# A change to a kernel

A Trainium2 kernel in raw Bass. Each change is traced through the code before it is run; then its result is given, and at the end why.

## The inputs

From the reference program:

~~~python
D_MODEL = 2048
BATCH = 1
SEQ = 256
DEPTH = 1
EPS = 1e-6
N_BRANCH = 3
BRANCH_WIDTH = D_MODEL // 4
SGU_GROUPS = 8
SGU_GROUP_DIM = BRANCH_WIDTH // SGU_GROUPS
SGU_CHUNK = 128
MOBA_HEADS = 8
MOBA_HEAD_DIM = BRANCH_WIDTH // MOBA_HEADS
MOBA_BLOCK = 256
MOBA_TOPK = 3
MOBA_QBLOCK = 64
POOL_WINDOWS = (2, 4, 8, 16)
POOL_GROUPS = 4
POOL_GROUP_DIM = BRANCH_WIDTH // POOL_GROUPS
IN_SPLIT_POINTS = tuple(BRANCH_WIDTH * i for i in range(1, 7))
IN_WIDTH = 6 * BRANCH_WIDTH + N_BRANCH * D_MODEL
D_FF = 11 * D_MODEL // 4
CONV_WIDTH = 3
N_MOD = 6
_first_inputs = first_inputs
_narrow_inputs = first_inputs
N_META = 16
MLA_HEADS = 16
Q_LORA = 512
KV_LORA = 512
QK_NOPE = 128
QK_ROPE = 64
V_HEAD = 128
ROPE_THETA = 10000.0
Q_BLOCK = 128
SSM_WIDTH = 1024
SSM_GROUP = 16
SSM_GROUPS = SSM_WIDTH // SSM_GROUP
SSM_STATE = 64
DT_MIN = 1e-3
DT_MAX = 1e-1
N_BRANCH_2 = 2
D_FF_2 = -(-8 * D_MODEL // (3 * 256)) * 256
OFF_Q = Q_LORA
OFF_KV = OFF_Q + KV_LORA
def setup_inputs(seed=0):
    out = dict(first_inputs(seed))
    for name, value in second_inputs(seed + 1).items():
        if name != "x":
            out[name + "_2"] = value
    return out
def setup_inputs(seed=0):
    import zlib
    import numpy as np
    out = dict(_drawn_inputs(seed))
    spreads = {}
    factors = {'meta_tokens_2': 8.0,
     'norm_mix_2': 8.0,
     'w_in_2': 4.114,
     'norm_q_2': 8.0,
     'w_q_up_2': 8.0,
     'norm_kv_2': 8.0,
     'w_kv_up_2': 7.282,
     'w_attn_proj_2': 7.275,
     'ssm_lambda_re_2': 64.0,
     'ssm_lambda_im_2': 64.0,
     'ssm_log_step_2': 64.0,
     'ssm_b_re_2': 64.0,
     'ssm_b_im_2': 64.0,
     'ssm_c_re_2': 64.0,
     'ssm_c_im_2': 64.0,
     'ssm_d_2': 5.05,
     'w_glu_val_2': 4.436,
     'w_glu_gate_2': 8.0,
     'w_out_2': 3.797,
     'norm_ffn_2': 64.0,
     'norm_final_2': 7.662}
    for name, (base, spread) in spreads.items():
        noise = np.random.default_rng([zlib.crc32(name.encode()), seed]).standard_normal(out[name].shape)
        drawn = base * np.exp(spread * noise) if base else spread * noise
        out[name] = __import__('jax').numpy.asarray(drawn.astype(out[name].dtype))
    for name, factor in factors.items():
        out[name] = (out[name] * factor).astype(out[name].dtype)
    return out
~~~

## The kernel

This version passes the check below. Parts that the changes do not touch are left out, as marked.

~~~python
from contextlib import ExitStack, contextmanager
import numpy as np
import concourse.bass as bass
from concourse import mybir
F32 = mybir.dt.float32
F32R = mybir.dt.float32r
ALU = mybir.AluOpType
ACT = mybir.ActivationFunctionType
AX = mybir.AxisListType
P = 128
D = 2048
KD = D // P
S = 256
TT = S // P
META = 16
L = S + META
LP = 320
C = 512
GK = 4
BW = 512
NMOD = 6
FF = 5632
KF = FF // P
FC = FF // 256
EPS = 1e-6
HEADS1, DH1 = 8, 64
HEADS2, NOPE, ROPE = 16, 128, 64
# ... lines 28 to 32 left out
KS = SSM // P
NST = 32
CH4 = 4
NCH = L // CH4
MCH = META // CH4
OCH = S // CH4
# ... lines 39 to 41 left out
TWO_PI = float(2 * np.pi)
CH_OUT1 = 18 + 12
CH_DOWN1 = 18 + 12 + 4 + FC
SSQ_LAT = 4
# ... lines 46 to 51 stand in the diff
           "p4", "p5", "mod4", "p6", "p7", "qk2", "mod_rows1", "mod5", "p8", "p9", "p10", "p11", "qk3", "mod6",
           "p12", "p13", "mod7", "p14", "p15", "mod8"]
N_EARLY = 8
SIDE = [N_EARLY + round(i * 62 / 35) for i in range(36)]
R1 = {n: 8 + i for i, n in enumerate(ROUNDS1)}
R_MERGE = 8 + len(ROUNDS1)
CH_GATES2 = 18 + 12 + 4 + FC + 4 + 4
DOWN_TILES = [4] * 8 + [3] * 4
G_IN1, G_MERGE, G_OUT1, G_UP, G_DOWN = 72, 12, 16, 88, 48
# ... lines 61 to 66 left out
class Tally:
# ... lines 68 to 77 left out
    def on_bank(self, b):
        if self.i is None:
            return (self.base + self.k + 1 - b) // 2
        return self.i * (self.per // 2) + (self.base + self.k + 1 - b) // 2
    def early(self, n):
        return self.i is None and self.base + self.k < n
    def add(self, n=1):
        self.k += n
# ... lines 86 to 101 left out
        self.eng, self.sem, self.t = eng, sem, Tally()
# ... lines 103 to 106 left out
def block_program(nc, a, out):
    with ExitStack() as ctx:
# ... lines 109 to 115 left out
        def sem(name):
            if name not in sems:
                sems[name] = ctx.enter_context(nc.semaphore(name))
            return sems[name]
# ... lines 120 to 124 left out
        def small(name, shape, dt=F32):
            t = at(name, shape, pos[0], dt)
            pos[0] += (int(np.prod(shape[1:])) * 4 + 31) // 32 * 32 / K
            return t
        ident = small("ident", [P, P])
        brow = small("bias_rows", [P, 2, C])
        wconv = small("conv_taps", [P, FC, 4, 4])
        mcol = small("mod_cols", [P, (NMOD - 2) * D // P])
        ones = small("ones", [P, 1])
        cond = small("cond", [P, KD])
        ssq = small("sumsq", [P, 8])
        rstd = small("rstd", [P, 8])
        mhalf = small("minus_half", [P, 8])
        sgub = small("sgu_b", [P, 8])
# ... lines 139 to 144 stand in the diff
        U = 86.75
        assert pos[0] <= U - 2 * B64, pos
        def u(name, shape, kb, dt=F32):
            return at(name, shape, U + kb, dt)
        ada1 = [u(f"ada1_{j}", [P, GK, C], 104 + 8 * j) for j in range(2)]
        macc1 = [u(f"mod_sum1_{j}", [P, C], 96 + 2 * j) for j in range(2)]
        ada2 = [u(f"ada2_{j}", [P, GK, C], 16 + 8 * j) for j in range(2)]
        macc2 = [u(f"mod_sum2_{j}", [P, C], 48 + 2 * j) for j in range(3)]
        ada3 = [u("ada3_0", [P, GK, C], 68), u("ada3_1", [P, GK, C], 112)]
# ... lines 154 to 162 left out
        xT = u("xT", [P, KD, S], 72)
# ... lines 164 to 184 left out
        sums1 = u("sums1", [P, TT, 4], 72.25)
        modt2 = u("mod_tmp2", [P, 2, S], 74)
        h2T = [u("h2T_hi", [P, KD, S], -B64, F32R), u("h2T_lo", [P, KD, S], 16 - B64, F32R)]
        hid = [u("hid_hi", [P, KF, S], 32, F32R), u("hid_lo", [P, KF, S], 76, F32R)]
        y2 = u("y2", [P, TT, D], 0)
        rowA3, rowB3 = u("rowA3", [P, D], 16), u("rowB3", [P, D], 24)
        n2 = u("n2", [P, TT, D], 0)
# ... lines 192 to 197 stand in the diff
        krw = u("kr_w", [P, KD, ROPE], 80)
        krwh = u("kr_w_hi", [P, KD, ROPE], 84, F32R)
        krwl = u("kr_w_lo", [P, KD, ROPE], 88, F32R)
        grow2 = u("g_rows2", [P, 2, LAT], 25)
# ... lines 202 to 204 left out
        kvT = [u("kvT_hi", [P, 4, LP], 106.25, F32R)[:, :, LP - L:], u("kvT_lo", [P, 4, LP], 111.25, F32R)[:, :, LP - L:]]
# ... lines 206 to 208 left out
        uT = u("uT", [P, KS, CH4, NCH], 84.25)
# ... lines 210 to 251 left out
        tp = [ctx.enter_context(nc.psum_tensor(f"tp{i}", [P, C], F32)) for i in range(2)]
# ... lines 253 to 255 left out
        ada_used, hi_made, lo_made, pe_used = sem("ada_used"), sem("hi_made"), sem("lo_made"), sem("pe_used")
# ... lines 257 to 259 left out
        acc_free = sem("acc_free")
        g1_saved = [sem("g1_saved0"), sem("g1_saved1")]
        tp_full, tp_hi = sem("tp_full"), sem("tp_hi")
        tp_free = [sem("tp_free0"), sem("tp_free1")]
        vt = brow[:].rearrange("p a b -> p (a b)")[:, 0:8 * NCH].rearrange("p (r q c) -> p r q c", r=2, q=4)
        sqj = brow[:, 0]
        gcol, gmix = mcol[:, 0:KD], mcol[:, KD:2 * KD]
        wflat = wconv[:].rearrange("p a b c -> p (a b c)")
        metaT = wflat[:, 0:KD * META].rearrange("p (k s) -> p k s", s=META)
        sums2 = wflat[:, 256:264].rearrange("p (t c) -> p t c", c=4)
# ... lines 270 to 274 left out
        def cols(t, n, w=C):
            return t[:, :, n * w:(n + 1) * w]
        def bank(n):
            return acc[n % 2]
        @block.sync
        def _(sp):
            def load(slot, src):
                sp.dma_start(raw[:, slot].rearrange("p k c -> p (k c)"), src).then_inc(raw_in[slot], 16)
            def row(t, g):
                return t[bass.ds(g, 1)].rearrange("g p n -> (g p) n")
            def load_ada(dst, slot, src):
                sp.dma_start(dst[slot][:].rearrange("p k c -> p (k c)"), src).then_inc(ada_in[slot], 16)
            def first(p):
                n, h = divmod(p, 2)
                src = a["ada_stream"][h * 4 * GK + n]
# ... lines 290 to 293 left out
                else:
                    if n >= 4:
                        sp.wait_ge(ada_used, n - 3)
                    sp.dma_start(adaf[n % 4][:].rearrange("p k c -> p (k c)"), src).then_inc(first_in[n % 4], 16)
            def early(s):
                if s >= 4:
                    sp.wait_ge(pe_used, s - 3)
# ... lines 301 to 309 left out
            for s in range(4, G_IN1):
                sp.wait_ge(pe_used, s + 1)
# ... lines 312 to 364 left out
            for n in range(8):
                for s in range(4):
                    one(g_lat + 16 + 4 * n + s)
                if n == 0:
                    sp.wait_ge(sem("u_out"), 32)
                    sp.wait_ge(sem("latT"), 1)
                    for k in range(CH4):
                        for q in range(4):
                            sp.dma_start(U2[k * 32:(k + 1) * 32].rearrange("p (j q) c -> p j q c", q=4)[:, :, q],
                                         a["u_dram"][q * 32:(q + 1) * 32, :, CH4 - 1 - k]).then_inc(sem("u_in"), 16)
                sp.wait_ge(sem("g_act"), n + 1)
                sp.dma_start(a["g_dram"][n], gst[n % 2][:]).then_inc(sem("g_saved"), 16)
# ... lines 377 to 415 left out
        def _(pool):
# ... lines 417 to 419 left out
            def fetch(name, dst, src):
                pool.dma_start(dst, src).then_inc(sem("ld_" + name), 16)
            def bc(row):
                return row.partition_broadcast(P)
            def rsqrt_mean(width, parts):
                pool.wait_ge(sem("ssq"), norms.n + 1)
# ... lines 426 to 430 left out
                pool.sem_inc(sem("rstd"), 1)
# ... lines 432 to 449 left out
            pool.wait_ge(tp_full, 8)
# ... lines 451 to 459 left out
            for n in range(2, 4 * 3 + BRANCH):
                pool.wait_ge(acc_free, n - 1)
# ... lines 462 to 465 left out
            def save_mod(count, src, n0, n1):
                pool.wait_ge(sem("mod_rows"), count)
                pool.dma_start(a["mod_dram"][n0:n1].rearrange("a (b p) -> (a b) p", p=P), src).then_inc(sem("mod_saved"), 16)
            def gate_back(i):
# ... lines 470 to 474 left out
                else:
                    pool.wait_ge(sem("pooledT"), 2)
                    pool.wait_ge(tp_full, R1["sgu1"] + 1)
# ... lines 478 to 484 left out
            def rsqrt_chunks(so_far):
                q = ssq[:].rearrange("p (t c) -> p t c", c=4)
                pool.wait_ge(sem("ysq"), so_far + 2)
                chain(g.tensor_tensor(rstd[:, 0:2], q[:, :, 0], q[:, :, 1], ALU.add))
                pool.wait_ge(sem("ysq"), so_far + 3)
                chain(g.tensor_tensor(rstd[:, 0:2], rstd[:, 0:2], q[:, :, 2], ALU.add))
                pool.wait_ge(sem("ysq"), so_far + 4)
                chain(g.tensor_tensor(rstd[:, 0:2], rstd[:, 0:2], q[:, :, 3], ALU.add))
                chain(g.tensor_scalar(rstd[:, 0:2], rstd[:, 0:2], 1.0 / D, EPS, ALU.mult, ALU.add))
                chain(g.tensor_tensor(rstd[:, 0:2], rstd[:, 0:2], mhalf[:, 0:2], ALU.pow))
                pool.sem_inc(sem("rstd"), 1)
            pool.wait_ge(sem("mgT"), 1)
# ... lines 497 to 505 stand in the diff
                    chain(g.tensor_tensor(o, o, mhalf[:, 0:2], ALU.pow))
# ... lines 507 to 516 stand in the diff
                    pool.wait_ge(sem("sums"), 4 * n - 3 + c)
# ... lines 518 to 524 stand in the diff
            pool.wait_ge(sem("sums"), 4)
            pool.wait_ge(sem("x_normed"), 4)
            pool.dma_start(a["x_dram"], x[:]).then_inc(sem("x_saved"), 16)
            save_mod(2, modr3[:], 3, 4)
            pool.wait_ge(sem("mod_saved"), 32)
            fetch("rows4", rowA3[:], bc(mod[5]))
            fetch("rows4", rowB3[:], bc(a["g_post_ffn"]))
            fetch("cols", gmix, a["norm_mix"])
# ... lines 533 to 536 left out
            pool.wait_ge(sem("ssq"), norms.n + 1)
            norms.add()
            mr = rstd[:META, 4:5]
            chain(g.tensor_tensor(mr, rsum[:META, 0:1], rsum[:META, 1:2], ALU.add))
            chain(g.tensor_tensor(mr, mr, rsum[:META, 2:3], ALU.add))
            chain(g.tensor_tensor(mr, mr, rsum[:META, 3:4], ALU.add))
# ... lines 543 to 549 stand in the diff
            pool.dma_start(a["x_dram"], x[:]).then_inc(sem("x_saved"), 16)
            pool.wait_ge(sem("in2_lo"), 1)
# ... lines 552 to 558 stand in the diff
            rsqrt_mean(LAT, [(P, 3, 5), (META, 5, 6)])
            fetch("mask2", mask2[:], a["mask2"])
            pool.wait_ge(sem("latT"), 1)
            fetch("ssm_w", braw[:, 0], a["ssm_b_re"])
# ... lines 563 to 650 left out
            def table(j):
                tiles = slice(4 * j, 4 * j + 4)
# ... lines 653 to 691 left out
            fetch("cols", gcol, a["norm_ffn"])
            for n in range(8):
                if n >= 2:
                    pool.wait_ge(sem("g_used"), n - 1)
                if n == 4:
# ... lines 697 to 706 stand in the diff
            m, rounds, his = Tally(), Tally(), Tally()
            sc = nc.scalar
            def split():
                s, w = m.slot, group_width(m)
                up = 0 if m.i is None else m.i * (m.per // 4)
                act.wait_ge(raw_in[s % 4], (up + s // 4 + 1) * 16)
                sc.activation(whi[:, s % 4, :, 0:w], raw[:, s % 4, :, 0:w], ACT.Copy).then_inc(hi_made, 1)
                m.add()
            def turn_hi(dst, w=2 * S):
                act.wait_ge(tp_full, rounds.n + 1)
                sc.activation(dst, tp[rounds.slot % 2][:, 0:w], ACT.Copy).then_inc(tp_hi, 1)
# ... lines 718 to 731 left out
            squares(lambda k: x[:, k], lambda k: xflat[:, k * D:(k + 1) * D], P, (0, 1)).then_inc(sem("ssq"), 1)
            act.wait_ge(ada_used, GK)
            sc.activation(rowc[:], ms[0][:], ACT.Copy).then_inc(sem("row_copied"), 1)
            for r in range(KD // 2):
                act.wait_ge(tp_full, r + 1)
                sc.activation(xflat[:, r * C:(r + 1) * C], tp[r % 2][:], ACT.Copy).then_inc(tp_free[r % 2], 1)
            for c in range(4):
# ... lines 739 to 741 left out
                if c > 0:
                    act.wait_ge(ada_used, GK * (c + 1))
                    sc.activation(rowc[:], ms[c % 2][:], ACT.Copy).then_inc(sem("row_copied"), 1)
# ... lines 745 to 756 left out
            def gate(n):
                act.wait_ge(acc_free, BRANCH + n + 1)
                v = gs1[n % 2][:].rearrange("p t c -> p (t c)")
                sc.activation(v, v, ACT.Sigmoid).then_inc(sem("g1_act"), 1)
            def gelu(n):
                act.wait_ge(acc_free, n + 1)
                v = pg[:, n].rearrange("p t c -> p (t c)")
                sc.activation(v, v, ACT.Gelu_apprx_tanh).then_inc(sem("p_act"), 1)
            def copy_round(r, dst, w):
                act.wait_ge(tp_full, r + 1)
                sc.activation(dst, tp[r % 2][:, 0:w], ACT.Copy).then_inc(tp_free[r % 2], 1)
            def hi_round(r, dst):
                act.wait_ge(tp_full, r + 1)
                sc.activation(dst, tp[r % 2][:], ACT.Copy).then_inc(tp_hi, 1)
            def pool_out(r):
# ... lines 772 to 776 left out
                sc.activation(y3T[0][:, 2, 2 * r:2 * r + 2], yp[:, 2 * r:2 * r + 2], ACT.Copy).then_inc(sem("yp_hi"), 1)
# ... lines 778 to 783 left out
            squares(lambda k: pg[:, V_, k], lambda k: sc1[:].rearrange("p a b -> p (a b)"), P, (0, 1)).then_inc(sem("ssq"), 1)
# ... lines 785 to 802 left out
            def qk_copy(hp):
                r = R1[f"qk{hp}"]
                act.wait_ge(tp_full, r + 1)
                q = qkT[:, hp % 2].rearrange("p a b -> p (a b)")
                sc.activation(q[:, 0:S], tp[r % 2][:, 0:S], ACT.Copy, scale=SCALE1)
                sc.activation(q[:, S:2 * S], tp[r % 2][:, S:2 * S], ACT.Copy).then_inc(tp_free[r % 2], 1)
            for hp in range(4):
# ... lines 810 to 812 left out
                for n in range(4):
                    w = (n % 2 + 1) * P
                    if (hp, n) == (2, 0):
                        to(b + 4)
                        r = R1["mod_rows1"]
                        act.wait_ge(tp_full, r + 1)
                        chain(sc.activation(modr1[0:D // P], tp[r % 2][0:D // P, 0:P], ACT.Copy))
                        act.sem_inc(tp_free[r % 2], 1)
# ... lines 821 to 827 left out
                sc.activation(y3T[0][:, 1, hp], ms[1][:, 0:S], ACT.Copy).then_inc(sem("y3_hi"), 1)
# ... lines 829 to 834 left out
            def chunk_squares(y, n, ready):
                act.wait_ge(acc_free, ready)
# ... lines 837 to 839 left out
                act.sem_inc(sem("ysq"), 1)
            def square(src, dst):
                chain(sc.activation(sqj[:], src, ACT.Square, accum_out=dst))
            def bank_squares(n, ready):
                act.wait_ge(pe_used, ready)
                for t in range(TT):
                    square(bank(n)[:, t], ssq[:, t * 4 + n:t * 4 + n + 1])
                act.sem_inc(sem("ysq"), 1)
            def x_squares(sums, n, new):
                act.wait_ge(sem("x_new"), new)
                for t in range(TT):
                    square(cols(x, n)[:, t], sums[:, t, n:n + 1])
                act.sem_inc(sem("sums"), 1)
            def normed(y, n, new, root):
                act.wait_ge(sem("x_new"), new)
                act.wait_ge(sem("rstd"), root)
                for t in range(TT):
                    ins = sc.activation(cols(y, n)[:, t], cols(x, n)[:, t], ACT.Copy, scale=rstd[:, 2 + t:3 + t])
                ins.then_inc(sem("x_normed"), 1)
            def hi_mod(n):
                for k in range(2 * n, 2 * n + 2):
                    act.wait_ge(tp_full, rounds.n + 1)
                    for q in range(2):
                        kk = 2 * k + q
                        ins = sc.activation(h2T[0][:, kk], tp[rounds.slot % 2][:, q * S:(q + 1) * S], ACT.Identity,
                                            scale=scol2[:, 0, kk:kk + 1], bias=mcol[:, KD + kk:KD + kk + 1])
                    ins.then_inc(tp_hi, 1)
                    rounds.add()
            def hi_gain(dst, col, n, off=0):
                for k in range(2 * n, 2 * n + 2):
                    act.wait_ge(tp_full, rounds.n + 1)
                    for q in range(2):
                        kk = 2 * k + q
                        ins = sc.activation(dst[:, kk, off:off + S], tp[rounds.slot % 2][:, q * S:(q + 1) * S], ACT.Copy,
                                            scale=col[:, kk:kk + 1])
                    ins.then_inc(tp_hi, 1)
                    rounds.add()
            act.wait_ge(sem("ld_x"), 32)
            g0 = G_IN1 + G_MERGE
# ... lines 879 to 899 left out
            def up1(c, last=False):
                act.wait_ge(pe_used, upc.n * 4 + (G_IN1 + G_MERGE + G_OUT1 + 4))
# ... lines 902 to 915 left out
                sc.activation(hid[0][:, bass.ds(c * 2, 2), :], zc[:, 0:2], ACT.Copy).then_inc(sem("hid_hi"), 1)
# ... lines 917 to 929 left out
            g0 = G_IN1 + G_MERGE + G_OUT1 + G_UP
            def down_squares(n):
                bank_squares(n, g0 + 12 * (n + 1))
            for n in range(4):
                for q in range(12):
                    if n and q == 2:
                        down_squares(n - 1)
                    if n == 1 and q == 4:
                        act.wait_ge(sem("ld_rows4"), 48)
                        for c in range(4):
                            ins = sc.activation(sqj[:META], nmeta[:, c * C:(c + 1) * C], ACT.Square, accum_out=rsum[:META, c:c + 1])
# ... lines 941 to 968 stand in the diff
            act.wait_ge(sem("ssq"), SSQ_LAT)
            squares(lambda k: kvlat[:, k], lambda k: latsq[:], P, (3, 4), True)
            squares(lambda k: kvlat[:META, 2], lambda k: latsq[:META, :], META, (5,)).then_inc(sem("ssq"), 1)
# ... lines 972 to 987 left out
            def gates(n):
                for _ in range((1, 2)[n] if n < 2 else 4):
                    split()
# ... lines 991 to 999 stand in the diff
                    split()
                    split()
                    act.wait_ge(sem("phase"), 1)
                    sc.activation(scol[:, 7], scol[:, 7], ACT.Sin).then_inc(sem("trig"), 1)
                    sc.activation(scol[:, 8], scol[:, 8], ACT.Sin).then_inc(sem("trig"), 1)
            def turn_copy(parts):
                act.wait_ge(tp_full, rounds.n + 1)
                t = tp[rounds.slot % 2]
                for dst, np_, c0, c1 in parts:
                    ins = sc.activation(dst, t[:np_, c0:c1], ACT.Copy)
                ins.then_inc(tp_free[rounds.slot % 2], 1)
                rounds.add()
            def q_copy(j):
                act.wait_ge(sem("qn_full"), j + 1)
                sc.activation(qnT[j % 2][:].rearrange("p h s -> p (h s)"), acc[0][:, 0], ACT.Copy).then_inc(sem("qn"), 1)
            def k_copy(j):
                act.wait_ge(sem("kn_full"), j + 1)
                sc.activation(knT[j % 2][:], acc[1][:, :, 0:L], ACT.Copy).then_inc(sem("kn"), 1)
            def v_copy(j):
                act.wait_ge(sem("v_full"), j + 1)
                sc.activation(vn2[j % 2][:, 0:2], acc[0][:, 0].rearrange("p (t d) -> p t d", t=2), ACT.Copy).then_inc(sem("vn"), 1)
# ... lines 1021 to 1036 left out
            def head_copy(e):
                act.wait_ge(sem("head_out"), e + 1)
                sc.activation(attf[:, e], acc[0][:, 1, 0:S], ACT.Copy).then_inc(sem("head_free"), 1)
            def att_hi(e0, e1):
                act.wait_ge(pe_used, G_BEFORE_HEADS + (2 * KS - 1 if e1 <= 8 else 2 * KS))
                act.wait_ge(sem("head_free"), e1)
                sc.activation(attT[0][:, e0:e1], attf[:, e0:e1], ACT.Copy).then_inc(sem("att_hi"), 1)
            for j in range(KS):
# ... lines 1045 to 1075 left out
                sc.activation(ys[:, 4 * j:4 * j + 4].rearrange("p q c -> p (q c)"), acc[0][:, 1, 0:4 * OCH], ACT.Copy).then_inc(sem("y_cp"), 1)
# ... lines 1077 to 1088 left out
            sc.activation(ysT[0][:].rearrange("p j (c t) -> p j c t", t=CH4), ysn[:].rearrange("p j t c -> p j c t"),
                          ACT.Copy).then_inc(sem("ys_hi"), 1)
# ... lines 1091 to 1097 left out
            for n in range(4):
                split()
                split()
                act.wait_ge(pe_used, m.n - 2)
                sc.activation(gtmp[:, n % 2], bank(0)[:], ACT.Sigmoid).then_inc(sem("glu_sig"), 1)
# ... lines 1103 to 1108 left out
            act.wait_ge(sem("ld_cols"), 48)
# ... lines 1110 to 1140 left out
            act.wait_ge(sem("rstd"), NORMS_X3 + 1)
            sc.activation(fin[:, 1], fin[:, 1], ACT.Copy, scale=rstd[:, 1:2]).then_inc(sem("fin1"), 1)
        @block.vector
        def _(dve):
            chain = Chain(dve, sem("dve_chain"))
            m, chunks, rounds, los, norms = Tally(), Tally(), Tally(), Tally(), Tally()
            v = nc.vector
            def split():
                s, w = m.slot, group_width(m)
                dve.wait_ge(hi_made, m.n + 1)
                v.tensor_tensor(wlo[:, s % 4, :, 0:w], raw[:, s % 4, :, 0:w], whi[:, s % 4, :, 0:w].bitcast(F32),
                                ALU.subtract).then_inc(lo_made, 1)
                m.add()
# ... lines 1154 to 1180 left out
                dve.wait_ge(sem("rstd"), norms.n + 1)
# ... lines 1182 to 1387 left out
            def x_new(y, n):
                for t in range(TT):
                    ins = v.scalar_tensor_tensor(cols(x, n)[:, t], cols(y, n)[:, t], rstd[:, t:t + 1], cols(x, n)[:, t], ALU.mult, ALU.add)
                ins.then_inc(sem("x_new"), 1)
            def lo_mod(n):
                for k in range(2 * n, 2 * n + 2):
# ... lines 1394 to 1400 left out
                    dve.sem_inc(tp_free[rounds.slot % 2], 1)
                    los.add()
                    rounds.add()
            def lo_gain(lo, hi, col, n, off=0):
                for k in range(2 * n, 2 * n + 2):
# ... lines 1406 to 1410 left out
                    ins.then_inc(tp_free[rounds.slot % 2], 1)
# ... lines 1412 to 1414 left out
            for n in range(4):
                for g in range(4):
# ... lines 1417 to 1431 left out
                    if n == 3 and g == 1:
                        mod_round(44)
                        dve.wait_ge(sem("ld_cols"), 16)
                        v.scalar_tensor_tensor(scol2[:, 0], mcol[:, 2 * KD:3 * KD], 1.0, scol2[:, 1], ALU.add, ALU.mult).then_inc(sem("mod_cols"), 1)
                dve.wait_ge(sem("ysq"), n + 1)
                gained(y1, n, rowA2)
            dve.wait_ge(acc_free, chunks.n)
# ... lines 1439 to 1449 left out
            def up1(c, last=False):
# ... lines 1451 to 1460 left out
                dve.sem_inc(acc_free, 1)
# ... lines 1462 to 1485 left out
            def down_gained(n):
                dve.wait_ge(sem("ysq"), 5 + n)
                gained(y2, n, rowA3)
            for n in range(4):
                for q in range(12):
# ... lines 1491 to 1501 left out
                    if n == 0 and q == 10:
                        dve.wait_ge(tp_full, rounds.n + 1)
                        chain(v.tensor_copy(modr3[:], tp[rounds.slot % 2][0:D // P, 0:P]))
                        dve.sem_inc(tp_free[rounds.slot % 2], 1)
                        dve.sem_inc(sem("mod_rows"), 1)
                        rounds.add()
                    if n == 1 and q == 8:
                        dve.wait_ge(sem("rstd"), R_META)
                        norms.add()
                        chain(v.tensor_scalar(nmeta[:], nmeta[:], rstd[:META, 4:5], None, ALU.mult))
                        dve.sem_inc(sem("row4"), 1)
                    if n == 2 and q == 4:
                        dve.wait_ge(sem("ld_cols"), 32)
                        dve.wait_ge(tp_full, rounds.n + 1)
                        chain(v.tensor_tensor(metaT, tp[rounds.slot % 2][:, 0:KD * META].rearrange("p (k s) -> p k s", s=META),
# ... lines 1517 to 1541 stand in the diff
                x1, x2 = half_of(src, 0), half_of(src, 1)
                chain(v.tensor_tensor(tmp[0], x1, cos, ALU.mult))
                chain(v.tensor_tensor(tmp[1], x2, sin, ALU.mult))
                chain(v.tensor_tensor(tmp[2], x2, cos, ALU.mult))
                chain(v.tensor_tensor(tmp[3], x1, sin, ALU.mult))
                chain(v.tensor_tensor(half_of(dst, 0), tmp[0], tmp[1], ALU.subtract))
                chain(v.tensor_tensor(half_of(dst, 1), tmp[2], tmp[3], ALU.add))
            def half_of(t, k):
                h = ROPE // 2
# ... lines 1551 to 1569 stand in the diff
            dve.wait_ge(sem("ld_kr"), 32)
            rstd_wait()
            for t in range(TT):
                chain(scaled(qlat[:, t], qlat[:, t], t, grow2[:, 0]))
            rstd_wait()
            for t in range(TT):
                chain(scaled(kvlat[:, t], kvlat[:, t], 3 + t, grow2[:, 1]))
            chain(scaled(kvlat[:META, 2], kvlat[:META, 2], 5, grow2[:META, 1], META))
            dve.sem_inc(sem("latn"), 1)
            for n in range(2):
# ... lines 1580 to 1586 stand in the diff
                turn_lo(*(d[:, 2 * k:2 * k + 2].rearrange("p a b -> p (a b)") for d in (qlT[1], qlT[0])))
            def kv_lo(k):
                turn_lo(kvT[1][:, k], kvT[0][:, k], L)
            turn_copy([(krT[:], P, 0, L)])
# ... lines 1591 to 1668 left out
            def rotate_out(j):
# ... lines 1670 to 1674 left out
                t0, t1 = (vt[:, r, :, 0:OCH] for r in range(2))
# ... lines 1676 to 1682 left out
            def q_rotate(j):
                dve.wait_ge(pe_used, G_BEFORE_HEADS + 2 * j + 1)
                half = ROPE // 2
# ... lines 1686 to 1690 left out
            def meta_v(j):
                dve.wait_ge(pe_used, G_BEFORE_HEADS + 2 * j + 2)
                v.tensor_copy(vn2[j % 2][:META, 2], acc[0][:META, 1, 2 * P:4 * P]).then_inc(sem("vm"), 1)
            def local_nat(j):
                dve.wait_ge(tp_full, rounds.n + 1)
# ... lines 1696 to 1698 left out
                dve.sem_inc(tp_free[rounds.slot % 2], 1)
# ... lines 1700 to 1705 left out
            def scale(j, n):
# ... lines 1707 to 1760 left out
            for n in range(4):
# ... lines 1762 to 1770 left out
                dve.sem_inc(acc_free, 1)
# ... lines 1772 to 1777 left out
            for n in range(4):
                finish(2)
                dve.wait_ge(sem("glu_sig"), n + 1)
                dve.sem_inc(acc_free, 1)
# ... lines 1782 to 1786 left out
                dve.sem_inc(acc_free, 1)
# ... lines 1788 to 1795 left out
            dve.wait_ge(sem("ld_cols"), 48)
            for n in range(4):
                b = finish(3)
                tt(cols(x, n), b[:], cols(x, n), ALU.add).then_inc(acc_free, 1)
# ... lines 1800 to 1803 left out
            def gated(c, first=False):
                for q in range(4):
                    split()
# ... lines 1807 to 1813 stand in the diff
                r2 = rrow.unsqueeze(1).to_broadcast([P, 2, S])
                tt(zc[:, 2:4], b[:, 0].rearrange("p (f s) -> p f s", s=S), r2, ALU.mult).then_inc(sem("z_rms"), 1)
                dve.wait_ge(sem("z_silu"), up2.n + 1)
                chain(tt(zc[:, 0:2], zc[:, 0:2], r2, ALU.mult))
                chain(tt(zc[:, 0:2], b[:, 1].rearrange("p (f s) -> p f s", s=S), zc[:, 0:2], ALU.mult))
                dve.sem_inc(acc_free, 1)
                dve.sem_inc(sem("z_mul"), 1)
                dve.wait_ge(sem("hid_hi"), up2.n + FC + 1)
# ... lines 1822 to 1829 left out
            for n in range(4):
                if n < 3:
                    b = finish(12)
                else:
                    for _ in range(10):
                        split()
                    dve.wait_ge(pe_used, N_GROUPS)
                    b = bank(chunks.slot)
                    chunks.add()
                tt(cols(x, n), b[:], cols(x, n), ALU.add).then_inc(acc_free, 1)
                if n == 0:
                    dve.wait_ge(sem("ld_rowF"), 16)
                dve.wait_ge(acc_free, chunks.n)
# ... lines 1843 to 1845 left out
            v.tensor_scalar(fin[:, 0], fin[:, 0], rstd[:, 0:1], None, ALU.mult).then_inc(sem("fin0"), 1)
        @block.tensor
        def _(pe):
            m, chunks, rounds = Tally(), Tally(), Tally()
            mm, tr = nc.tensor.matmul, nc.tensor.transpose
            def begin_chunk():
                if not chunks.early(2):
                    pe.wait_ge(acc_free, chunks.n - 1)
# ... lines 1854 to 1859 left out
            def end_group(ins):
                ins.then_inc(pe_used, 1)
                m.add()
            def three(o, sh, sl, mh, ml, start, stop, share=False):
# ... lines 1864 to 1870 stand in the diff
                for i, n in enumerate(groups):
                    if ahead:
                        ahead(i)
                    s = begin_group()
                    if hidden and k + n == kt:
                        pe.wait_ge(sem("hid_lo"), hidden)
                    for t in range(tiles):
                        for q in range(n):
# ... lines 1879 to 1884 stand in the diff
                                        whi[:, s, q], wlo[:, s, q], k + q == 0, k + q == kt - 1)
                    k += n
                    end_group(ins)
            def cols_chunk(xT, ahead=None):
                b = begin_chunk()[:].rearrange("p a (b s) -> p (a b) s", s=S)
                for g in range(KD // GK):
                    if ahead:
                        ahead(g)
# ... lines 1893 to 1899 left out
            def turn(blocks):
                if not rounds.early(2):
                    pe.wait_ge(tp_free[rounds.slot % 2], rounds.on_bank(rounds.slot % 2))
# ... lines 1903 to 1907 left out
                ins.then_inc(tp_full, 1)
# ... lines 1909 to 1912 left out
            def turned():
                for b in range(2):
                    pe.wait_ge(tp_free[b], rounds.on_bank(b))
# ... lines 1916 to 1968 left out
            sums = Tally()
# ... lines 1970 to 1976 left out
            def copied(r):
                pe.wait_ge(tp_free[r % 2], r // 2 + 1)
            def ring(name):
                r = rounds.n
                assert R1[name] == r, (name, r)
                pe.wait_ge(tp_free[r % 2], rounds.on_bank(r % 2))
# ... lines 1983 to 1986 left out
            def mod_turn(macc):
                pe.wait_ge(mod_acc, sums.n + 1)
# ... lines 1989 to 2028 left out
            pe.wait_ge(acc_free, Z_ + 1)
# ... lines 2030 to 2037 left out
            def qk_turn(hp):
                pe.wait_ge(acc_free, K_ + 1)
# ... lines 2040 to 2056 left out
            def pv1(hp, n):
                h, qt = divmod(n, 2)
                copied(R1[f"p{4 * hp + n}"])
                if n == 0:
                    if hp:
                        pe.wait_ge(sem("y3_lo"), hp)
                    else:
                        pe.wait_ge(sem("yp_hi"), 2)
                        pe.wait_ge(acc_free, VA_ + 1)
# ... lines 2066 to 2135 left out
            def settle():
                for t in range(TT):
                    mm(ms[1][:, t * P:(t + 1) * P], ones[:].to_broadcast([P, P]), ident[:], start=True, stop=True)
            def quarter(src, n):
                r = rounds.n
# ... lines 2141 to 2151 stand in the diff
                return ahead
            def down(hid_count):
                pe.wait_ge(sem("hid_lo"), hid_count - 1)
                with engine_loop(pe, 2, (m, 24), (chunks, 2)) as i:
                    for _ in range(2):
                        rows_chunk(hid, TT, DOWN_TILES, hidden=hid_count)
            def up_pairs(n):
                with engine_loop(pe, n, (m, 8), (chunks, 2)) as i:
# ... lines 2160 to 2175 left out
            def gate2(i):
# ... lines 2177 to 2179 left out
                    pe.wait_ge(sem("mod_cols"), 3)
                    turn([(mcol[:, 48:64], 0)])
            pe.wait_ge(sem("hid_lo"), FC - 1)
            for n in range(4):
# ... lines 2184 to 2196 stand in the diff
            rows_chunk(nT, TT, [4] * 4, META, meta=ms[0], ahead=kr_turn)
            turned()
            for n in range(2):
                b = begin_chunk()
                banks = [b[:, 0, 0:L], b[:, 1, 0:L]] + [t[:, 0:L] for t in (tp, ms)[n]]
# ... lines 2202 to 2214 left out
            def lat_turns(g):
                if g == 0:
                    pe.wait_ge(acc_free, chunks.n - 2)
# ... lines 2218 to 2285 left out
            def local(j):
                pe.wait_ge(tp_free[rounds.slot % 2], rounds.on_bank(rounds.slot % 2))
# ... lines 2288 to 2291 left out
                ins.then_inc(tp_full, 1)
                rounds.add()
            def scores(j, n):
# ... lines 2295 to 2305 left out
                mm(bk[:, 0:w], qrT[j % 2][h * ROPE:(h + 1) * ROPE, qt * P:(qt + 1) * P],
                   krT[h * ROPE:(h + 1) * ROPE, 0:w], start=False, stop=True).then_inc(sem("sc_full"), 1)
# ... lines 2308 to 2343 left out
            pe.wait_ge(acc_free, chunks.n)
# ... lines 2345 to 2365 left out
            for j in range(KS):
# ... lines 2367 to 2385 left out
                r1 = p_turn(j, 1)
# ... lines 2387 to 2397 left out
                r2 = p_turn(j, 2)
# ... lines 2399 to 2409 left out
            for n in range(1, 4):
                if n > 1:
                    pe.wait_ge(acc_free, chunks.n - 1)
# ... lines 2413 to 2415 left out
            pe.wait_ge(acc_free, chunks.n)
# ... lines 2417 to 2424 left out
            for n in range(4):
                b = begin_chunk()
                for g in range(4):
# ... lines 2428 to 2434 left out
                    if g == 1 and n:
                        pe.wait_ge(acc_free, CH_OUT2 + n)
                        x_r.append(quarter(x, n - 1))
            def first_up(g):
                if g == 2:
                    pe.wait_ge(acc_free, CH_OUT2 + 4)
                    x_r.append(quarter(x, 3))
                if g == 3:
# ... lines 2443 to 2449 stand in the diff
            cols_chunk(h2T)
            up_pairs(FC // 2 - 1)
            down(2 * FC)
def kernel(**inputs):
# ... lines 2454 to 2457 left out
    def groups(w, tiles=None, width=C):
        k, n = w.shape
        tiles = tiles or [GK] * (k // (P * GK))
        res = []
        for c in range(0, n, width):
            k0 = 0
# ... lines 2464 to 2542 left out
    half = ROPE // 2
# ... lines 2544 to 2568 left out
~~~

## The check

Each version is built for the chip and then run in the instruction-level simulator with its race detector on. The run must end, and the outputs must be finite and agree with the reference within bounds. A version can fail by a data race, a semaphore race, a deadlock, NaN or inf, wrong values, a read of memory that it has not written, or a refusal by the build. The simulator fills memory that was never written with NaN and refuses most reads of bytes that still belong to an earlier tile.

## Change 1, to the kernel above

~~~diff
--- before.py
+++ after.py
@@ -46,6 +46,7 @@
 CH_DOWN2 = CH_DOWN1 + 4 + 4 + 8 + 4 + 8 + 4 + FC
 CH_OUT2 = CH_DOWN2 - FC - 4
 R_OUT1, R_META, R_DOWN1, NORMS_X3 = 3, 5, 6, 10
+R_X2 = 67
 BRANCH = 6
 V_, U_, Z_, Q_, K_, VA_ = range(BRANCH)
 ROUNDS1 = ["ws0", "ws1", "mod0", "sgu0", "sgu1", "mod1", "qk0", "mod2", "p0", "p1", "p2", "p3", "qk1", "mod3",
@@ -139,6 +140,7 @@
         pscale = small("pool_scale", [P, 4])
         nmax = small("neg_max", [P, 4])
         rsum = small("row_sum", [P, 4])
+        rx2 = small("rstd_x2", [P, 2])
         rinv = small("row_inv", [P, 4])
         ssmd = small("ssm_d", [P, KS])
         B64 = 64 / K
@@ -192,6 +194,7 @@
         nmeta = u("n_meta", [META, D], 24)
         nT = [u("nT_hi", [P, KD, LP], 32, F32R)[:, :, LP - L:], u("nT_lo", [P, KD, LP], 52, F32R)[:, :, LP - L:]]
         gst = [u(f"gate_stage{j}", [P, TT, C], 88.25 - 62 * j) for j in range(2)]
+        rall = u("r_full2", [P, L], 12)
         qlat = u("q_lat", [P, TT, LAT], 0)
         kvlat = u("kv_lat", [P, 3, LAT], 4)
         krn = u("k_rope", [P, 3, 2, ROPE], 10)
@@ -497,9 +500,9 @@
             fetch("rows2", rowA2[:], bc(mod[2]))
             fetch("rows2", rowB2[:], bc(a["g_post_mix"]))
             fetch("cols", scol2[:, 1], a["g_pre_ffn"])
-            def roots(so_far, sums, n):
+            def roots(so_far, sums, n, r2):
                 q = ssq[:].rearrange("p (t c) -> p t c", c=4)
-                r1, r2 = rstd[:, 0:2], rstd[:, 2:4]
+                r1 = rstd[:, 0:2]
                 add = lambda o, a_, b_: chain(g.tensor_tensor(o, a_, b_, ALU.add))
                 def root(o, src):
                     chain(g.tensor_scalar(o, src, 1.0 / D, EPS, ALU.mult, ALU.add))
@@ -507,10 +510,18 @@
                     pool.sem_inc(sem("rstd"), 1)
                 pool.wait_ge(sem("ysq"), so_far + 2)
                 add(r1, q[:, :, 0], q[:, :, 1])
-                for c in (2, 3):
-                    pool.wait_ge(sem("ysq"), so_far + c + 1)
-                    add(r1, r1, q[:, :, c])
-                root(r1, r1)
+                pool.wait_ge(sem("ysq"), so_far + 3)
+                add(r1, r1, q[:, :, 2])
+                if n == 1:
+                    pool.wait_ge(sem("ysq"), so_far + 4)
+                    add(r1, r1, q[:, :, 3])
+                    root(r1, r1)
+                else:
+                    chain(g.tensor_scalar(r1, r1, 1.0 / D, EPS, ALU.mult, ALU.add))
+                    pool.wait_ge(sem("ysq"), so_far + 5)
+                    chain(g.scalar_tensor_tensor(r1, q[:, :, 3], 1.0 / D, r1, ALU.mult, ALU.add))
+                    chain(g.tensor_tensor(r1, r1, mhalf[:, 0:2], ALU.pow))
+                    pool.sem_inc(sem("rstd"), 1)
                 pool.wait_ge(sem("sums"), 4 * n - 2)
                 add(r2, sums[:, :, 0], sums[:, :, 1])
                 for c in (2, 3):
@@ -518,7 +529,7 @@
                     add(r2, r2, sums[:, :, c])
                 root(r2, r2)
             pool.wait_ge(pe_used, G_IN1 + G_MERGE + 4)
-            roots(0, sums1, 1)
+            roots(0, sums1, 1, rstd[:, 2:4])
             pool.wait_ge(sem("mod_rows"), 1)
             fetch("wconv", wconv[:], a["conv"])
             pool.wait_ge(sem("x_new"), 4)
@@ -543,7 +554,7 @@
             chain(g.tensor_scalar(mr, mr, 1.0 / D, EPS, ALU.mult, ALU.add))
             chain(g.tensor_tensor(mr, mr, mhalf[:META, 0:1], ALU.pow))
             pool.sem_inc(sem("rstd"), 1)
-            roots(4, sums2, 2)
+            roots(4, sums2, 2, rx2[:])
             fetch("krw", krw[:], a["w_kr"])
             fetch("krw", rope[:], a["rope"])
             pool.wait_ge(sem("x_new"), 8)
@@ -552,7 +563,7 @@
             fetch("kr", grow2[:, 0], bc(a["norm_q"]))
             fetch("kr", grow2[:, 1], bc(a["norm_kv"]))
             pool.wait_ge(sem("x_saved"), 32)
-            pool.wait_ge(sem("x_normed"), 8)
+            pool.wait_ge(tp_full, R_X2 + 8)
             for j, name in enumerate(("lam_re", "lam_im", "log_step")):
                 fetch("ssm", scol[:, j], a[name])
             rsqrt_mean(LAT, [(P, 0, 2)])
@@ -697,10 +708,10 @@
                     pool.wait_ge(pe_used, G_BEFORE_HEADS + G_HEADS + G_PROJ)
                     fetch("xre", x[:], a["x_dram"])
                 fetch(f"gate{n % 2}", gbuf[n % 2][:], a["g_dram"][n])
-            rsqrt_chunks(8)
+            rsqrt_chunks(9)
             pool.wait_ge(pe_used, N_GROUPS - G_DOWN)
             fetch("rowF", rowF[:], bc(a["norm_final"]))
-            rsqrt_chunks(12)
+            rsqrt_chunks(13)
         @block.scalar
         def _(act):
             chain = Chain(act, sem("act_chain"))
@@ -941,28 +952,30 @@
                             chain(ins)
                         act.sem_inc(sem("ssq"), 1)
                     split()
-            bank_squares(3, g0 + G_DOWN)
+            act.wait_ge(sem("part_full"), 1)
+            square(bank(3)[:, 0], ssq[:, 3:4])
+            act.sem_inc(sem("ysq"), 1)
+            act.wait_ge(pe_used, g0 + G_DOWN)
+            square(bank(3)[:, 1], ssq[:, 7:8])
+            act.sem_inc(sem("ysq"), 1)
             rounds.add(1)
-            split()
-            for n in range(4):
-                x_squares(sums2, n, 5 + n)
             sc.activation(nT[0][:, :, 0:META], metaT, ACT.Copy).then_inc(sem("in2_hi"), 1)
             act.wait_ge(sem("ld_cols"), 32)
-            normed(y2, 0, 5, R_DOWN1 + 1)
-            normed(y2, 1, 6, R_DOWN1 + 1)
             hi_gain(nT[0], gmix, 0, META)
-            normed(y2, 2, 7, R_DOWN1 + 1)
             hi_gain(nT[0], gmix, 1, META)
             split()
-            normed(y2, 3, 8, R_DOWN1 + 1)
             hi_gain(nT[0], gmix, 2, META)
+            x_squares(sums2, 0, 5)
             hi_gain(nT[0], gmix, 3, META)
+            for n in range(1, 4):
+                x_squares(sums2, n, 5 + n)
+            split()
             split()
             act.wait_ge(sem("ld_krw"), 32)
             sc.activation(krwh[:], krw[:], ACT.Copy).then_inc(sem("in2_hi"), 1)
             for _ in range(5):
                 split()
-            rounds.add(1)
+            rounds.add(2)
             act.wait_ge(sem("lat"), 1)
             squares(lambda k: qlat[:, k], lambda k: latsq[:], P, (0, 1)).then_inc(sem("ssq"), 1)
             act.wait_ge(sem("lat"), 2)
@@ -991,9 +1004,12 @@
                 act.wait_ge(pe_used, G_BEFORE_HEADS - 32 + 4 * (n + 1))
                 if n >= 2:
                     act.wait_ge(sem("g_saved"), 16 * (n - 1))
-                chain(sc.activation(gst[n % 2][:], bank(n)[:], ACT.Sigmoid))
+                for t in range(TT):
+                    ins = sc.activation(gst[n % 2][:, t], bank(n)[:, t], ACT.Sigmoid, scale=rx2[:, t:t + 1])
+                chain(ins)
                 act.sem_inc(sem("g_act"), 1)
                 act.sem_inc(acc_free, 1)
+            act.wait_ge(sem("rstd"), R_DOWN1 + 1)
             for n in range(8):
                 gates(n)
                 if n == 0:
@@ -1517,25 +1533,34 @@
                                               gmix.unsqueeze(2).to_broadcast([P, KD, META]), ALU.mult))
                         dve.sem_inc(tp_free[rounds.slot % 2], 1)
                         rounds.add()
-            down_gained(3)
-            dve.wait_ge(acc_free, chunks.n)
+            b = bank(chunks.slot)
+            chunks.add()
+            dve.wait_ge(sem("ysq"), 8)
+            chain(v.tensor_tensor(cols(y2, 3)[:, 0], b[:, 0], rowA3[:, 3 * C:4 * C], ALU.mult))
             dve.wait_ge(sem("ld_x"), 48)
             rstd_wait()
             norms.add()
-            for n in range(4):
+            for n in range(2):
                 x_new(y2, n)
-            split()
             dve.wait_ge(sem("in2_hi"), 1)
             v.tensor_tensor(nT[1][:, :, 0:META], metaT, nT[0][:, :, 0:META].bitcast(F32), ALU.subtract).then_inc(sem("in2_lo"), 1)
             lo_gain(nT[1], nT[0], gmix, 0, META)
+            x_new(y2, 2)
+            dve.wait_ge(sem("ysq"), 9)
+            chain(v.tensor_tensor(cols(y2, 3)[:, 1], b[:, 1], rowA3[:, 3 * C:4 * C], ALU.mult))
+            dve.sem_inc(acc_free, 1)
             lo_gain(nT[1], nT[0], gmix, 1, META)
+            x_new(y2, 3)
+            split()
             split()
             lo_gain(nT[1], nT[0], gmix, 2, META)
             lo_gain(nT[1], nT[0], gmix, 3, META)
             dve.wait_ge(sem("in2_hi"), 2)
             v.tensor_tensor(krwl[:], krw[:], krwh[:].bitcast(F32), ALU.subtract).then_inc(sem("in2_lo"), 1)
             b = finish(2)
-            chain(v.tensor_copy(qlat[:], b[:]))
+            dve.wait_ge(sem("rstd"), R_DOWN1 + 1)
+            for t in range(TT):
+                chain(v.tensor_scalar(qlat[:, t], b[:, t], rx2[:, t:t + 1], None, ALU.mult))
             dve.sem_inc(acc_free, 1)
             dve.sem_inc(sem("lat"), 1)
             def rotate(dst, src, cos, sin, tmp):
@@ -1551,19 +1576,27 @@
                 return t[:, :, k * h:(k + 1) * h] if len(t.shape) == 3 else t[:, :, :, k * h:(k + 1) * h]
             split()
             dve.wait_ge(sem("ld_krw"), 32)
-            dve.wait_ge(sem("kr"), 1)
+            dve.wait_ge(sem("part_full"), 2)
             v.tensor_copy(krT[0:ROPE, :], ms[1][0:ROPE, 0:L]).then_inc(sem("kr_copied"), 1)
             split()
+            chain(v.memset(rall[:, 0:META], 1.0))
+            dve.wait_ge(tp_full, rounds.n + 1)
+            chain(v.tensor_copy(rall[:, META:L], tp[rounds.slot % 2][:, 0:S]))
+            dve.sem_inc(tp_free[rounds.slot % 2], 1)
+            rounds.add()
             dve.wait_ge(tp_full, rounds.n + 1)
             for np_, t0, t1 in ((P, 0, 2), (META, 2, 3)):
                 src = tp[rounds.slot % 2][:np_, t0 * ROPE:t1 * ROPE].rearrange("p (t d) -> p t d", d=ROPE)
                 rotate(krn[:np_, t0:t1, 0], src, rope[:np_, 0, t0:t1], rope[:np_, 1, t0:t1],
                        [ropet[:np_, q, t0:t1] for q in range(4)])
+                if t0 == 0:
+                    chain(v.tensor_tensor(krn[:, 0:TT, 0], krn[:, 0:TT, 0], rx2[:].unsqueeze(2).to_broadcast([P, TT, ROPE]), ALU.mult))
                 chain(v.tensor_copy(krn[:np_, t0:t1, 1], krn[:np_, t0:t1, 0]))
             dve.sem_inc(tp_free[rounds.slot % 2], 1)
             rounds.add()
             b = finish(2)
-            chain(v.tensor_copy(kvlat[:, 0:2], b[:]))
+            for t in range(TT):
+                chain(v.tensor_scalar(kvlat[:, t], b[:, t], rx2[:, t:t + 1], None, ALU.mult))
             chain(v.tensor_copy(kvlat[:META, 2], ms[0][:META, :]))
             dve.sem_inc(acc_free, 1)
             dve.sem_inc(sem("lat"), 1)
@@ -1580,7 +1613,8 @@
                 b = finish()
                 for j in range(4):
                     src = b[:, j, 0:L] if j < 2 else (tp, ms)[n][j - 2][:, 0:L]
-                    chain(v.tensor_copy(uT[:, 4 * n + j], src.rearrange("p (c s) -> p s c", s=CH4)))
+                    chain(v.tensor_tensor(uT[:, 4 * n + j], src.rearrange("p (c s) -> p s c", s=CH4),
+                                          rall[:].rearrange("p (c s) -> p s c", s=CH4), ALU.mult))
                 dve.sem_inc(acc_free, 1)
                 dve.sem_inc(sem("u_nat"), 1)
             def q_lo(k):
@@ -1807,7 +1841,7 @@
                     if first and q == 0:
                         lo_x(3)
                     if first and q == 2:
-                        dve.wait_ge(sem("r_full"), 1)
+                        dve.wait_ge(sem("part_full"), 3)
                         chain(v.tensor_copy(rrow, ms[0][:, 0:S]))
                         norms.add()
                 b = finish(0)
@@ -1864,7 +1898,7 @@
                 mm(o, sl, mh, start=start, stop=False, skip_group_check=share)
                 mm(o, sh, ml, start=False, stop=False, skip_group_check=share)
                 return mm(o, sh, mh, start=False, stop=stop, skip_group_check=share)
-            def rows_chunk(xT, tiles, groups, off=0, k0=0, meta=None, hidden=None, ahead=None):
+            def rows_chunk(xT, tiles, groups, off=0, k0=0, meta=None, hidden=None, ahead=None, half=False):
                 b = begin_chunk()
                 k = 0
                 kt = sum(groups)
@@ -1879,6 +1913,8 @@
                             c0 = off + t * P
                             ins = three(b[:, t], xT[0][:, k0 + k + q, c0:c0 + P], xT[1][:, k0 + k + q, c0:c0 + P],
                                         whi[:, s, q], wlo[:, s, q], k + q == 0, k + q == kt - 1)
+                        if half and t == 0 and k + n == kt:
+                            ins.then_inc(sem("part_full"), 1)
                     if meta is not None:
                         for q in range(n):
                             ins = three(meta[0:META, :], xT[0][:, k + q, 0:META], xT[1][:, k + q, 0:META],
@@ -2141,11 +2177,11 @@
                 for k in range(2 * n, 2 * n + 2):
                     turn([(src[:, t, (2 * k + q) * P:(2 * k + q + 1) * P], q * S + t * P) for q in range(2) for t in range(TT)])
                 return r
-            def quarters(y, count):
+            def quarters(y, count, made="x_normed"):
                 r = []
                 def ahead(g):
                     for n in ((0, 1), (2,), (3,), ())[g]:
-                        pe.wait_ge(sem("x_normed"), count + n + 1)
+                        pe.wait_ge(sem(made), count + n + 1)
                         r.append(quarter(y, n))
                     copied(r[g])
                     copied(r[g] + 1)
@@ -2184,13 +2220,21 @@
                 if n == 2:
                     pe.wait_ge(sem("row4"), 2)
                     turn([(nmeta[:, k * P:(k + 1) * P], k * META) for k in range(KD)])
-                rows_chunk(hid, TT, DOWN_TILES, hidden=FC, ahead=None if n else gate2)
-            rows_chunk(nT, TT, [4] * 4, META, ahead=quarters(y2, 4))
+                rows_chunk(hid, TT, DOWN_TILES, hidden=FC, ahead=None if n else gate2, half=n == 3)
+            assert rounds.n == R_X2, rounds.n
+            rows_chunk(nT, TT, [4] * 4, META, ahead=quarters(x, 4, "x_new"))
             pe.wait_ge(sem("in2_lo"), 2)
             for k in range(KD):
                 ins = three(ms[1][0:ROPE, 0:L], krwh[:, k], krwl[:, k], nT[0][:, k], nT[1][:, k], k == 0, k == KD - 1)
-            ins.then_inc(sem("kr"), 1)
+            ins.then_inc(sem("part_full"), 1)
             def kr_turn(g):
+                if g == 0:
+                    pe.wait_ge(sem("rstd"), R_DOWN1 + 1)
+                    pe.wait_ge(tp_free[rounds.slot % 2], rounds.on_bank(rounds.slot % 2))
+                    for t in range(TT):
+                        ins = mm(tp[rounds.slot % 2][:, t * P:(t + 1) * P], rx2[:, t:t + 1].to_broadcast([P, P]), ident[:], start=True, stop=True)
+                    ins.then_inc(tp_full, 1)
+                    rounds.add()
                 if g == 1:
                     pe.wait_ge(sem("kr_copied"), 1)
                     turn([(krT[0:ROPE, META:META + P], 0), (krT[0:ROPE, META + P:L], ROPE), (krT[0:ROPE, 0:META], 2 * ROPE)])
@@ -2443,7 +2487,7 @@
                     pe.wait_ge(sem("rstd"), NORMS_X3)
                     for t in range(TT):
                         ins = mm(ms[0][:, t * P:(t + 1) * P], rstd[:, t:t + 1].to_broadcast([P, P]), ident[:], start=True, stop=True)
-                    ins.then_inc(sem("r_full"), 1)
+                    ins.then_inc(sem("part_full"), 1)
                 copied(x_r[g])
                 copied(x_r[g] + 1)
             cols_chunk(h2T, first_up)
~~~

### Trace

**Step 1. The hunks in order.**
- Constants: adds `R_X2 = 67`.
- Small buffers: adds `rx2` [P,2], 8 bytes padded to 32.
- `rall` [P,272] at U+12 KiB, 1088 bytes.
- Pool `roots`: r2 becomes an argument; for n = 2 it waits on `ysq` values so_far+2, +3 and +5, and uses `scalar_tensor_tensor` on GpSimd.
- Pool: the wait before the `scol` loads moves from `x_normed` to `tp_full`; `rsqrt_chunks` takes 9 and 13.
- ACT: the last down chunk is squared in halves; the four `normed(y2, ...)` calls go; `x_squares` and the `split()` calls move; `rounds.add(2)`; sigmoids are scaled by `rx2`.
- DVE: the last gain is split into halves; `x_new`, `split` and `lo_gain` are reordered; `rx2` scales qlat, kvlat and the rope keys; `rall` scales uT.
- DVE and PE: `kr` and `r_full` are renamed `part_full`, with a first increment in the last down chunk.
- PE: the transposes read `x` after `x_new`; one added round broadcasts `rx2`.

**Step 2. Is the deferred norm the same arithmetic?** nT now holds x·gmix without the row scale. `qlat` and `kvlat[:, 0:2]` are multiplied by `rx2`, the sigmoid input has `scale=rx2[:, t:t + 1]`, the rope keys are multiplied for t 0 and 1, and uT is multiplied by `rall`. Meta rows were already scaled by `nmeta`, and `rall[:, 0:META]` is 1.0. Columns META..271 of nT are the tokens, which matches `rall[:, META:L]`. Every consumer shown is scaled once.

**Step 3. Are `rstd` values and `rx2` ready?** `R_META` is 5, so the two roots of `roots(4, ...)` give 6 and 7. All `rx2` readers wait for `R_DOWN1 + 1` = 7, or follow such a wait on their queue; the gates have `act.wait_ge(sem("rstd"), R_DOWN1 + 1)`. This closes.

**Step 4. `ysq`.** y1 gives 4, chunks 0 to 2 of y2 give 5, 6 and 7, and the two halves give 8 and 9. Pool waits 6, 7 and 9, and column 3 of both rows is complete at 9. Later groups start from 9 and 13. The counts agree. The Trainium skill does not say whether GpSimd takes `scalar_tensor_tensor`; this stays a small doubt.

**Step 5. Half-chunk reads of PSUM.** Each `b[:, t]` is 512 fp32, which is 2 KiB, one bank. `part_full` is attached to the last matmul of t = 0. The PSUM page of the Trainium skill says that matmuls finish in order and that different banks do not collide, so ACT may read bank t = 0 while PE fills t = 1. DVE reads after `ysq` 8 and 9, hence after ACT. PE's next chunk uses the other accumulator, and its `acc_free` wait of `chunks.n - 1` needs only down chunk 2. No cycle arises from the late `acc_free`.

**Step 6. `part_full`.** Its increments are the down half (1), the rope matmul (2) and the x3 broadcast (3). All are on PE in program order, and the waits are 1, 2 and 3. This closes.

**Step 7. Memory.** `rall` covers y2's row 1, columns 1024 to 1295. DVE is the last reader of these columns in `x_new(y2, 2)`, and its memset comes three chained instructions later. `krn` ends at 11.5 KiB. Other residents are left out. Pool's `tp_full >= R_X2 + 8` means that all eight transposes of `x` are done, and the ACT reads of `x` precede `sums` 8, which `roots` has awaited.

**Step 8. Transposition rounds.** Quarters 0 to 3 of x are rounds 67,68; 69,70; 71,72; and 73,74. Two banks alternate. Each turn waits `tp_free[rounds.slot % 2]`, which `lo_gain` raises on DVE. So rounds 71 and 72 need `lo_gain` 1, and rounds 73 and 74 need `lo_gain` 2. The added round 75 uses bank 1: `on_bank` is (75+1-1)//2 = 37, the odd rounds 1 to 73. ACT's `rounds.add(2)` matches rounds 75 and 76.

**Step 9. Does the new order of splits and gains still run?** ACT, after the squares:
`hi_gain 0`, `hi_gain 1`, split A, `hi_gain 2`, `x_squares 0`, `hi_gain 3`, `x_squares 1..3`, split B, split C.
DVE:
`x_new 0,1`, `lo_gain 0`, `x_new 2`, second half, `lo_gain 1`, `x_new 3`, split, split, `lo_gain 2`, `lo_gain 3`.

A DVE split waits `dve.wait_ge(hi_made, m.n + 1)`, one ACT split per DVE split. With the two queues level at the end of the down loop, DVE's first split meets A, and its second needs B. B stands behind `hi_gain 3`, which waits `tp_full` 74. Its first trip waits on round 73, which needs round 71 freed by `lo_gain 2`. `lo_gain 2` stands behind DVE's second split. That closes a cycle: DVE split 2 → ACT split B → `hi_gain 3` → PE round 73 → DVE `lo_gain 2` → DVE split 2.

In the earlier order the pairs were split/split, then gains 0 and 1, split/split, then gains 2 and 3, with no cycle.

**Step 10. Are the queues level?** Let ACT lead DVE by d splits there. The cycle needs d = 0; d ≥ 1 escapes. The down loop on ACT makes one `split()` for each of 48 q, and DVE's matching lines are left out. After the loop ACT makes 3 + 5 = 8 splits before waiting for `lat`, and DVE makes 2 + 2 + 2 + 2 = 8 before `lat` 2, exactly the 4 + 4 groups of the two latent chunks. ACT's first gates fit the same exact counting: `(1, 2)` plus the two extra splits of n == 0, then 4 per chunk, which leaves ACT no surplus if it enters the gates with three splits in hand. This points to d = 0, though the lines between do not prove it.

**Step 11. Can anything else free the cycle?** `split` on ACT sits only at those places. PE's `ahead(3)` makes no turn, since its tuple is `()`, and quarter 3 is in `ahead(2)`, whose turns wait on `tp_free` before group 2. Only `lo_gain` raises `tp_free` for these rounds. No other line breaks the loop.

**Step 12. Rest.** `tensor_scalar` and `tensor_tensor` from PSUM have one PSUM input each, and the broadcasts are SBUF. `uT` reads PSUM and `rall`. Each is legal for VectorE by the PSUM page.

**Step 13. Weighing.** Arithmetic, counts, banks and memory hold as far as printed. The split order makes a cross-engine wait cycle unless ACT enters one split ahead, and the printed counts favour level queues. The small doubt on the GpSimd instruction ranks behind it. The forecast is a hang in the second block's input projection.

Verdict before the run: it deadlocks (chance of passing: 23 in 100).

### Result

The version was refused by the build.

~~~text
ValueError: I-1246: Engine Pool is invalid for TensorScalarPtr instruction. Must be DVE. A scalar_tensor_tensor runs only on the Vector engine (DVE), and the compiler refuses the program. Use nc.vector.scalar_tensor_tensor
  line 2610, in kernel: block_program(nc, aps, out)
  line 418, in block_program: @block.gpsimd
  line 557, in _: roots(4, sums2, 2, rx2[:])
  line 522, in roots: chain(g.scalar_tensor_tensor(r1, q[:, :, 3], 1.0 / D, r1, ALU.mult, ALU.add))
~~~

## Trying a fix

Step 4 left the instruction as a doubt; I-1246 settles it: TensorScalarPtr is invalid on Engine Pool, and line 522, reached from line 557, issues it as `g.scalar_tensor_tensor`. The repair must supply the same multiply and add from Pool's own operations, with `r2`, unread before `rstd` 7, as safe scratch.

~~~diff
--- before.py
+++ after.py
@@ -520,5 +520,6 @@
                     chain(g.tensor_scalar(r1, r1, 1.0 / D, EPS, ALU.mult, ALU.add))
                     pool.wait_ge(sem("ysq"), so_far + 5)
-                    chain(g.scalar_tensor_tensor(r1, q[:, :, 3], 1.0 / D, r1, ALU.mult, ALU.add))
+                    chain(g.tensor_scalar(r2, q[:, :, 3], 1.0 / D, 0.0, ALU.mult, ALU.add))
+                    add(r1, r1, r2)
                     chain(g.tensor_tensor(r1, r1, mhalf[:, 0:2], ALU.pow))
                     pool.sem_inc(sem("rstd"), 1)
~~~

Both replacements use instruction forms that `roots` already issues on Pool, each chained, so the refusal goes. `rx2` is overwritten by the real sum before `rstd` 7 lets any reader in, and no count outside the chain moves. The larger risk is a fault the refusal hid: DVE's second `split` before `lo_gain` 2 may wait on ACT's `split` behind `hi_gain` 3, if the queues enter level. Chance of passing: 56 in 100.

The patched version deadlocked.

~~~text
DeadlockException: Deadlock detected!
simulate(): machine quiescent with 42 timeline(s) still parked — deadlock:
  core 0 I-1254: parked on SemWait { wait: SyncWait { sync_type: semaphore, id: 171, ant_name: Some("sums"), wait_mode: sem_ge_imm, wait_value: Some(6), wait_reg: None }, receive_overhead_ns: 35 }
  core 0 I-1256: parked on DeviceAcquire { device: Engine { engine: Pool, component: WAIT_STAGE }, role: OTHER, parts: DeviceParts { mask: 65535, mode: 0 } }
  core 0 I-12927: parked on DeviceAcquire { device: Engine { engine: PE, component: WAIT_STAGE }, role: OTHER, parts: DeviceParts { mask: 65535, mode: 0 } }
  core 0 I-12927: parked on SemWait { wait: SyncWait { sync_type: semaphore, id: 122, ant_name: Some("tp_free1"), wait_mode: sem_ge_imm, wait_value: Some(36), wait_reg: None }, receive_overhead_ns: 29 }
[cut]
~~~

### A second try, on top of the first

The first cause was right: the build accepts the program, and the deadlock it hid, traced in Step 9, now shows. PE's I-12927 waits for `tp_free1` 36. For bank 1 that is 73//2, so round 73 waits for round 71, freed by `lo_gain` 2. Two DVE splits stand before that gain. The second needs ACT's split behind `hi_gain` 3, which needs rounds 73 and 74. Pool's I-1254 waits for `sums` 6, from `x_squares` 1, also behind `hi_gain` 3. The rest is cut. `ahead(2)` follows groups 0 and 1, so PE has already had both splits, and the blocked DVE split likely serves group 3. Round 73 can do without it. Moving it behind `lo_gain` 3 breaks the cycle; ACT's order can stay, and so can the split counts.

~~~diff
--- before.py
+++ after.py
@@ -1554,7 +1554,7 @@
             x_new(y2, 3)
             split()
-            split()
             lo_gain(nT[1], nT[0], gmix, 2, META)
             lo_gain(nT[1], nT[0], gmix, 3, META)
+            split()
             dve.wait_ge(sem("in2_hi"), 2)
             v.tensor_tensor(krwl[:], krw[:], krwh[:].bitcast(F32), ALU.subtract).then_inc(sem("in2_lo"), 1)
~~~

After its first split DVE reaches `lo_gain` 2, which frees rounds 71 and 72. PE then issues 73 and 74, and `hi_gain` 3, the remaining `x_squares` and ACT's next split follow, so Pool gets `sums` 8. DVE still makes eight splits before `lat` 2. The remaining risk is a race or a wrong value in the later code that neither run reached, above all around `rall` and the shared regions left out. Chance of passing: 72 in 100.

The patched version passed the check.

The run confirms both repairs together: Pool's product and sum through `r2` build, and the new DVE order ends with correct values; no chip ran it. The patch cures both faults. It gives up the second of the two DVE splits ahead of `lo_gain` 2 and 3, and keeps the split counts. That the moved split serves group 3 is a guess over left-out lines, which the pass does not prove.

## Why change 1 failed

Two rules decide the case. The first is the build's own, given in its message: `scalar_tensor_tensor` belongs to the Vector engine. Before the change `roots` used only `tensor_tensor` and `tensor_scalar` on Pool, and the printed `scalar_tensor_tensor` calls went through `v`. The call with n = 1 never takes the `else` branch.

The second concerns queues that hand work to each other, directly or through a third queue, here PE. Each issues in program order, so a wait must not stand ahead of an increment that the other queue needs before it can satisfy that wait. With ACT and DVE level in splits, DVE's second split stood ahead of `lo_gain` 2, while ACT's matching one stood behind `hi_gain` 3. Before the change ACT made two splits ahead of `hi_gain` 2, and DVE two ahead of `lo_gain` 2, so neither split waited for a later gain.

On a chip. The build refuses this version, so no program exists and nothing reaches a chip.

The trace in hindsight. Step 4 met the refused instruction and left it as "a small doubt". Step 12 then checked operands "for VectorE" only, and step 13 ranked the doubt last. The engine was in plain sight: `g` inside `roots`, under the Pool program. A build refusal also comes before any hang.

Step 9 found a real second fault. Its cycle depends on d = 0, and the two runs bear that out: the first stopped with PE before round 73, and moving only DVE's second split let the program pass. Step 10's count did not prove it. The printed gates make 1 + 2 + 6·4 + 2 = 29 splits for 32 groups, so ACT must have at least three in hand there; that does not show ACT and DVE level at the end of the down loop.

The patched version leaves ACT's order alone and makes DVE's second split after `lo_gain(nT[1], nT[0], gmix, 3, META)`, which removes the cycle.

To carry over. When a change adds an instruction kind to an engine's program, check that this engine may issue that kind before weighing any schedule; then, where two queues trade splits and gains, pair their orders one by one, because a refusal can hide a deadlock.
